# A change to a kernel

A Trainium2 kernel in raw Bass. Each change is traced through the code before it is run; then its result is given, and at the end why.

## The inputs

From the reference program:

~~~python
D_MODEL = 1024
BATCH = 1
SEQ = 512
DEPTH = 2
N_MIXERS = 2
N_GLA_LAYERS = (DEPTH + 1) // 2
N_SWA_LAYERS = DEPTH // 2
GLA_HEADS = 4
GLA_DK = D_MODEL // 2
GLA_DV = D_MODEL
GLA_HK = GLA_DK // GLA_HEADS
GLA_HV = GLA_DV // GLA_HEADS
GLA_GATE_RANK = 16
GLA_GATE_NORMALIZER = 16.0
GLA_CHUNK = 64
GLA_IN = 2 * GLA_DK + 2 * GLA_DV + GLA_GATE_RANK
SWA_HEAD_DIM = 64
SWA_Q_HEADS = D_MODEL // SWA_HEAD_DIM
SWA_GROUP = 8
SWA_KV_HEADS = SWA_Q_HEADS // SWA_GROUP
SWA_WINDOW = 128
SWA_BLOCK = SWA_WINDOW
SWA_IN = (SWA_Q_HEADS + 2 * SWA_KV_HEADS) * SWA_HEAD_DIM
D_FF = 4 * D_MODEL
NORM_EPS = 1e-6
POOL_WINDOWS = (2, 4, 8, 16)
POOL_GROUP = D_MODEL // 8
POOL_WIDTH = POOL_GROUP * len(POOL_WINDOWS)
SSM_D_INNER = D_MODEL
SSM_HEAD_DIM = 64
SSM_HEADS = SSM_D_INNER // SSM_HEAD_DIM
SSM_GROUPS = 2
SSM_STATE = 128
SSM_CONV = 4
SSM_CHUNK = 128
SSM_CONV_DIM = SSM_D_INNER + 2 * SSM_GROUPS * SSM_STATE
EVEN_IN = POOL_WIDTH + SSM_D_INNER + SSM_CONV_DIM + SSM_HEADS
def setup_inputs(seed=0):
    out = dict(first_inputs(seed))
    for name, value in second_inputs(seed + 1).items():
        if name != "x":
            out[name + "_2"] = value
    return out
def setup_inputs(seed=0):
    import zlib
    import numpy as np
    out = dict(_drawn_inputs(seed))
    spreads = {}
    factors = {'gla_b_gate_up': 8.0,
     'swa_sinks': 7.274,
     'pool_scale_2': 3.714,
     'conv_b_2': 8.0,
     'd_skip_2': 8.0,
     'ssm_norm_w_2': 4.522,
     'q_norm_w_2': 8.0,
     'kv_norm_w_2': 5.023,
     'fgate_b_2': 29.944}
    for name, (base, spread) in spreads.items():
        noise = np.random.default_rng([zlib.crc32(name.encode()), seed]).standard_normal(out[name].shape)
        drawn = base * np.exp(spread * noise) if base else spread * noise
        out[name] = __import__('jax').numpy.asarray(drawn.astype(out[name].dtype))
    for name, factor in factors.items():
        out[name] = (out[name] * factor).astype(out[name].dtype)
    return out
~~~

## The kernel

This version passes the check below. Parts that the changes do not touch are left out, as marked.

~~~python
import itertools
from contextlib import ExitStack
from dataclasses import dataclass
import numpy as np
import concourse.bass as bass
from concourse import mybir
F32 = mybir.dt.float32
F32R = mybir.dt.float32r
U32 = mybir.dt.uint32
BF16 = mybir.dt.bfloat16
ALU = mybir.AluOpType
ACT = mybir.ActivationFunctionType
# ... lines 13 to 26 left out
V_MIXPRE, V_MLPPRE, V_BQ, V_BK, V_BV, V_PSC, V_CW, V_CB, V_SN, V_QN, V_KN = 0, 16, 32, 40, 41, 42, 46, 94, 106, 114, 118
# ... lines 28 to 45 left out
    half = 16
# ... lines 47 to 58 left out
        self.sem, self.n, self.at = sem, 0, {}
    def tick(self, *key, by=1):
        self.n += by
        if key:
            self.at[key] = self.n
        return by
    def name(self, *key):
        self.at[key] = self.n
# ... lines 67 to 69 left out
    def wait_ge(self, sig, *key):
        value = sig.n if not key else sig.at[key] if self.counted else sig.at.get(key, 0)
        if self.passed.get(sig, 0) < value:
            self.passed[sig] = value
            self.e.wait_ge(sig.sem, value)
# ... lines 75 to 80 left out
def program(nc, d, out):
    with ExitStack() as ctx:
# ... lines 83 to 201 left out
        sc = Sig(ctx.enter_context(nc.semaphore("scalar_done")))
        ve = Sig(ctx.enter_context(nc.semaphore("vector_done")))
# ... lines 204 to 212 left out
        BA, BB = [0, 1, 2, 3], [4, 5, 6, 7]
# ... lines 214 to 221 left out
        def vcol(c):
            return VC[:, c:c + 1]
# ... lines 224 to 251 left out
        def weight_hi(e, w, i):
# ... lines 253 to 258 left out
            e.activation(WH[:, s, 0:n], WS[:, s, 0:n], ACT.Copy).then_inc(hi.sem, hi.tick(i))
# ... lines 260 to 323 left out
                    q.then_inc(mm.sem, mm.tick("used", i0 + kc))
                yield HEAD - 1
            k1 = nk - tail
            for kc in range(k0, k1):
                w.wait_ge(lo, i0 + kc)
                for half in range(2):
                    for at in ready(kc, half):
                        w.wait_ge(*at)
                n = count(kc)
                turns = [(kc, m) for m in range(n)]
                if late and kc < 2:
                    turns = ([(0, 0), (0, 1)], [(1, 0), (1, 1), (0, 2), (0, 3), (1, 2), (1, 3)])[kc]
                for k, m in turns:
                    if k == 0 and held.get(banks[m]):
                        w.wait_ge(*held[banks[m]])
                    q = three(k, m)
                    if k == nk - 1:
                        q.then_inc(mm.sem, mm.tick("done", name, m))
                    elif m == n - 1:
                        q.then_inc(mm.sem, mm.tick("used", i0 + k))
                if kc == nk - 1:
                    mm.name("used", i0 + kc)
                yield kc
            for m in range(count(k1) if tail else 0):
                for kc in range(k1, nk):
                    w.wait_ge(lo, i0 + kc)
                    for half in range(2):
                        for at in ready(kc, half):
                            w.wait_ge(*at)
                    if kc == 0 and held.get(banks[m]):
                        w.wait_ge(*held[banks[m]])
                    q = three(kc, m)
                    if kc == nk - 1:
                        q.then_inc(mm.sem, mm.tick("done", name, m))
                    elif m == count(kc) - 1:
                        q.then_inc(mm.sem, mm.tick("used", i0 + kc))
                yield "bank", m
            if tail:
                mm.name("used", i0 + nk - 1)
        def narrow(e, w, name, src, b, xs, ready, held):
            if name not in first:
                first[name] = i = len(stream)
                rows = src[:, :].rearrange("(k p) c -> p k c", p=P)
                stream.append([(0, 384, rows[:, :, 3072:3088], 0), (0, 384, rows[:, :, 3056:3088], 16),
                               (384, 80, src[0:P, 0:80])])
                beside.add(i)
            i = first[name]
            w.wait_ge(lo, i)
            w.wait_ge(*held[b])
            for kc in range(8):
                for half in range(2):
                    for at in ready(kc, half):
                        w.wait_ge(*at)
                for x in xs[kc]:
                    q = e.matmul(PS[b][:, :], WH[:, i % NS, 48 * kc:48 * kc + P], x, start=kc == 0 and x is xs[0][0],
                                 stop=kc == 7 and x is xs[7][1])
            q.then_inc(mm.sem, mm.tick("done", name, 0))
            mm.name("used", i)
        def run(steps):
            for _ in steps:
                pass
        def pe_feat(e, w, name, src, toks, half, banks, held, tiles=False):
            order = [(j, c, t) for j in range(4) for c in range(2) for t in range(2)]
            if tiles:
                order = [(j, c, t) for t in range(2) for j in range(3) for c in range(2)] + order[12:]
            for j, c, t in order:
                b = banks[j]
                if (c, t) == (0, 0) and held.get(b):
                    w.wait_ge(*held[b])
                w.wait_ge(*toks(2 * half + t), j // 2)
                q = e.transpose(PS[b][:, (2 * c + t) * P:(2 * c + t + 1) * P], src(2 * half + t, 2 * j + c), IDENT)
                if (c, t) == (1, 1):
                    q.then_inc(mm.sem, mm.tick("feat", name, half, j))
                    held[b] = (ve, "feat", name, half, 2 * j + 1)
        def act_feat(e, w, name, half, banks, gain, free, js=range(4)):
            hs = slice(256 * half, 256 * half + 256)
            for j in js:
                p = PS[banks[j]]
                w.wait_ge(mm, "feat", name, half, j)
                for at in free:
# ... lines 404 to 420 stand in the diff
                    e.tensor_tensor(AL[:, 2 * j:2 * j + 2, hs], p[:, :].rearrange("p (c n) -> p c n", c=2),
                                    AH[:, 2 * j:2 * j + 2, hs].bitcast(F32), ALU.subtract).then_inc(
                                        ve.sem, ve.tick("feat", name, half, 2 * j))
                    ve.name("feat", name, half, 2 * j + 1)
                else:
                    for c in range(2):
                        k = 2 * j + c
                        e.scalar_tensor_tensor(AL[:, k, hs], p[:, 256 * c:256 * c + 256], vcol(gain + k),
# ... lines 429 to 435 stand in the diff
        def dve_norm_mid(e, w, name, t):
            w.wait_ge(sc, "sq", name, t)
            e.tensor_scalar(stc(6, t), stc(5, t), 1.0 / D, 1e-6, ALU.mult, ALU.add).then_inc(
                ve.sem, ve.tick("ms", name, t))
        def pool_norm_mid(e, w, name, t):
            w.wait_ge(ve, "ms", name, t)
            e.tensor_tensor(stc(7, t), stc(6, t), CK[:, C_PW:C_PW + 1], ALU.pow).then_inc(
                po.sem, po.tick("rstd", name, t))
        def dve_norm_out(e, w, name, t):
            w.wait_ge(po, "rstd", name, t)
            for z in range(2) if t == 3 else [0]:
                c = slice(512 * z, 512 * z + 512) if t == 3 else slice(0, D)
                e.tensor_scalar(Y[:, t, c], X[:, t, c], stc(7, t), None, ALU.mult).then_inc(
                    ve.sem, ve.tick("hn", name, t, z))
            ve.name("hn", name, t, 1)
            ve.name("hn", name, t)
        def pe_rms_close(e, w, name, wsrc, nk, xs, ready, held, evict="sum", head=None, fill=None):
            for kc in gemm(e, w, name + ".0", "T", wsrc(0), nk, xs, BB, ready, held, head=head, late=fill is not None):
                if fill is not None:
                    fill(kc)
            for t in range(NT):
                held[BB[t]] = (ve, evict, name, t, 0)
            run(gemm(e, w, name + ".1", "T", wsrc(1), nk, xs, BA, ready, held, tail=TAIL))
            for t in range(NT):
                held[BA[t]] = (ve, evict, name, t, 1)
        def act_put(e, w, name, t, cg, b, other):
            if other is None:
                w.wait_ge(mm, "done", f"{name}.{cg}", t)
                w.wait_ge(sc)
                e.activation(JUNK[:, 0:512], PS[b][:, :], ACT.Square, accum_out=stc(cg, t)).then_inc(
                    sc.sem, sc.tick("psq", name, t, cg))
            else:
                w.wait_ge(ve, "sum", name, t, cg)
                w.wait_ge(sc)
                q = TB[:, t // 2, (t % 2) * 512:(t % 2) * 512 + 512]
                e.activation(JUNK[:, 0:512], q, ACT.Square, accum_out=stc(cg, t)).then_inc(
                    sc.sem, sc.tick("psq", name, t, cg))
        def dve_put(e, w, name, t, cg, b, other, w_row, wtok, part="both"):
            o, wr = Y[:, t, cg * 512:(cg + 1) * 512], w_row[:, cg * 512:(cg + 1) * 512]
            if other is None:
                w.wait_ge(sc, "psq", name, t, cg)
                w.wait_ge(*wtok)
                e.tensor_tensor(o, PS[b][:, :], wr, ALU.mult).then_inc(ve.sem, ve.tick("put", name, t, cg))
                return
            q = TB[:, t // 2, (t % 2) * 512:(t % 2) * 512 + 512]
            if part != "gain":
                ap, at = other(t, cg)
                w.wait_ge(mm, "done", f"{name}.{cg}", t)
                w.wait_ge(*at)
                if cg:
                    w.wait_ge(sc, "psq", name, t, 0)
                e.tensor_tensor(q, PS[b][:, :], ap, ALU.add).then_inc(ve.sem, ve.tick("sum", name, t, cg))
            if part == "sum":
                return
            w.wait_ge(ve, "sum", name, t, cg)
            w.wait_ge(*wtok)
            e.tensor_tensor(o, q, wr, ALU.mult).then_inc(ve.sem, ve.tick("put", name, t, cg))
        def dve_mean0(e, w, name, t):
            w.wait_ge(sc, "psq", name, t, 0)
            e.tensor_scalar(stc(2, t), stc(0, t), 1.0 / D, 1e-6, ALU.mult, ALU.add).then_inc(
                ve.sem, ve.tick("mean0", name, t))
        def dve_mean1(e, w, name, t):
            w.wait_ge(sc, "psq", name, t, 1)
            w.wait_ge(ve, "mean0", name, t)
            e.scalar_tensor_tensor(stc(3, t), stc(1, t), 1.0 / D, stc(2, t), ALU.mult, ALU.add).then_inc(
                ve.sem, ve.tick("mean", name, t))
        def pool_rstd(e, w, name, t):
            w.wait_ge(ve, "mean", name, t)
            e.tensor_tensor(stc(4, t), stc(3, t), CK[:, C_PW:C_PW + 1], ALU.pow).then_inc(
                po.sem, po.tick("prstd", name, t))
        def dve_add(e, w, name, t, by_halves=False):
            w.wait_ge(po, "prstd", name, t)
            w.wait_ge(ve, "put", name, t, 1)
            for z in range(2) if by_halves else [0]:
                c = slice(512 * z, 512 * z + 512) if by_halves else slice(0, D)
                e.scalar_tensor_tensor(X[:, t, c], Y[:, t, c], stc(4, t), X[:, t, c], ALU.mult, ALU.add).then_inc(
                    ve.sem, ve.tick("x", name, t, z))
            ve.name("x", name, t, 1)
            ve.name("x", name, t)
        def act_rms_close(e, w, name, nk, other, gain, normed, free, head=None):
# ... lines 516 to 532 left out
            if other is None:
                act_put(e, w, name, 3, 1, BA[3], other)
                act_feat(e, w, name, 0, BA, gain, free, [0])
            else:
                run(late)
                act_feat(e, w, name, 0, BA, gain, free, [0])
                act_put(e, w, name, 3, 1, BA[3], other)
            act_feat(e, w, name, 0, BA, gain, free, [1])
            next(late, None)
            sumsq(2)
            act_feat(e, w, name, 0, BA, gain, free, [2])
            sumsq(3)
            run(late)
            act_feat(e, w, name, 0, BA, gain, free, [3])
        def dve_rms_close(e, w, name, other, w_row, wtok, gain, normed, free, head=None):
# ... lines 548 to 567 left out
            if other is None:
                fit(3)
                dve_add(e, w, name, 2)
                dve_feat(e, w, name, 0, BA, gain, free, [0, 1])
# ... lines 572 to 574 left out
                dve_feat(e, w, name, 0, BA, gain, free, [2])
# ... lines 576 to 578 left out
            else:
                dve_put(e, w, name, 3, 1, BA[3], other, w_row, wtok, "sum")
                dve_add(e, w, name, 2)
                dve_put(e, w, name, 3, 1, BA[3], other, w_row, wtok, "gain")
                dve_mean1(e, w, name, 3)
                dve_feat(e, w, name, 0, BA, gain, free, [0])
# ... lines 585 to 587 left out
                dve_feat(e, w, name, 0, BA, gain, free, [1])
# ... lines 589 to 591 left out
                dve_feat(e, w, name, 0, BA, gain, free, [2])
            if normed:
                dve_norm_out(e, w, name, 3)
            dve_feat(e, w, name, 0, BA, gain, free, [3])
# ... lines 596 to 621 left out
        def dve_ln_put(e, w, name, t, cg, b, scale):
            o = X[:, t, cg * 512:(cg + 1) * 512]
            w.wait_ge(mm, "done", f"{name}.{cg}", t)
            if scale == 1.0:
                w.wait_ge(ve, "part", name, t, cg)
            e.scalar_tensor_tensor(o, o, scale, PS[b][:, :], ALU.mult, ALU.add).then_inc(
# ... lines 628 to 685 left out
        def dve_ln_close(e, w, name, b0, b1, scale, g, b_, gtok, free, last=False):
# ... lines 687 to 689 left out
            for t in range(NT):
                dve_ln_put(e, w, name, t, 0, b0[t], scale)
            for t in range(3):
                if t:
                    dve_ln_out(e, w, name, t - 1, b_)
                dve_ln_put(e, w, name, t, 1, b1[t], scale)
                dve_ln_var(e, w, name, t)
                dve_ln_centre(e, w, name, t, g, gtok)
            dve_ln_put(e, w, name, 3, 1, b1[3], scale)
            dve_ln_var(e, w, name, 3)
            if not last:
                dve_feat(e, w, name, 0, b1, None, free, range(2))
            dve_ln_out(e, w, name, 2, b_)
            dve_ln_centre(e, w, name, 3, g, gtok)
            if not last:
                dve_feat(e, w, name, 0, b1, None, free, [2])
            dve_ln_out(e, w, name, 3, b_)
            if not last:
                dve_feat(e, w, name, 0, b1, None, free, [3])
        def act_ln_close(e, w, name, nk, b1, free, last=False):
# ... lines 710 to 719 left out
            else:
# ... lines 721 to 723 left out
                e.activation(X[:, 2, :], X[:, 2, :], ACT.Copy, scale=ST[:, 78:79]).then_inc(
# ... lines 725 to 769 left out
        def act_mlp(e, w, name, gain, normed, head):
            for half in range(2):
# ... lines 772 to 788 left out
                if half:
                    act_rms_close(e, w, name, 16, mlp_part(name), gain, normed, [(mm, "done", name + ".1", 3)])
                    return
                for cg in range(2):
                    b = BA if cg else BB
                    run(weight_steps(weight_hi, e, w, f"{name}.dn{cg}", 16))
                    for t in range(NT):
                        w.wait_ge(mm, "done", f"{name}.dn{cg}", t)
                        e.activation(Y[:, t, cg * 512:(cg + 1) * 512], PS[b[t]][:, :], ACT.Copy).then_inc(
# ... lines 798 to 800 left out
        def dve_mlp(e, w, name, w_row, wtok, gain, normed, head):
# ... lines 802 to 814 left out
            dve_rms_close(e, w, name, mlp_part(name), w_row, wtok, gain, normed, [(mm, "done", name + ".1", 3)])
# ... lines 816 to 850 left out
        def act_ffn(e, w, name, o, head, gains, last):
            sets = itertools.cycle(ffn_banks(o))
            for part, (g0, g1) in enumerate(FFN):
                for g in range(g0, g1):
# ... lines 855 to 860 left out
                    for m in range(2):
# ... lines 862 to 870 left out
                        e.activation(HH[:, j, :], HT[:, k, :], ACT.Copy).then_inc(sc.sem, sc.tick("hid", name, n))
# ... lines 872 to 945 left out
        def pe_gla(e, w, held):
            def first_half():
# ... lines 948 to 952 left out
                for t in range(2):
                    w.wait_ge(ve if t else sc, "hn", "n0", t)
                    for j in range(4):
                        for c in range(2):
                            q = e.transpose(PS[BA[j]][:, (2 * c + t) * P:(2 * c + t + 1) * P], y_tile(t, 2 * j + c), IDENT)
                        if t:
                            q.then_inc(mm.sem, mm.tick("feat", "n0", 0, j))
                            held[BA[j]] = (ve, "feat", "n0", 0, 2 * j + 1)
            def second_half():
                pe_feat(e, w, "n0", y_tile, lambda t: (ve, "hn", "n0", t), 1, BA, held)
# ... lines 963 to 966 left out
            run(gemm(e, w, "gla.q", "F", cols(gw, 0, 512), 8, AHL, gA, feats("n0"), held, head=second_half))
            for h in range(4):
                held[gA[h]] = (ve, "q", h)
            narrow(e, w, "gla.r", gw, gB[0], AHL, feats("n0"), held)
# ... lines 971 to 980 left out
            for kc in gemm(e, w, "gla.k", "F", cols(gw, 512, 512), 8, AHL, gC, feats("n0"), held):
# ... lines 982 to 995 left out
            for kc in gemm(e, w, "gla.v0", "T", cols(gw, 1024, 512), 8, AHL, gA, feats("n0"), held):
# ... lines 997 to 1008 left out
            for kc in gemm(e, w, "gla.v1", "T", cols(gw, 1536, 512), 8, AHL, gB, feats("n0"), held):
# ... lines 1010 to 1051 left out
            for kc in gemm(e, w, "gla.g0", "T", cols(gw, 2048, 512), 8, AHL, gA, feats("n0"), held, tail=1):
# ... lines 1053 to 1059 left out
            for kc in gemm(e, w, "gla.g1", "T", cols(gw, 2560, 512), 8, AHL, gA, feats("n0"), held, tail=2):
# ... lines 1061 to 1076 left out
        def act_gla(e, w):
# ... lines 1078 to 1082 left out
            act_sumsq(e, w, "n0", 0)
            w.wait_ge(ld["x1"], 0)
            w.wait_ge(sc)
            e.activation(JUNK[:, 0:512], X[:, 1, 512:D], ACT.Square, accum_out=stc(5, 1)).then_inc(
                sc.sem, sc.tick("sq", "n0", 1))
            w.wait_ge(po, "rstd", "n0", 0)
            e.activation(Y[:, 0, :], X[:, 0, :], ACT.Copy, scale=stc(7, 0)).then_inc(sc.sem, sc.tick("hn", "n0", 0))
            for i in range(2):
                weight_hi(e, w, i)
            act_feat(e, w, "n0", 0, BA, V_MIXPRE, [], range(2))
# ... lines 1093 to 1095 left out
            act_sumsq(e, w, "n0", 3)
            for i in range(4, 6):
                weight_hi(e, w, i)
                act_feat(e, w, "n0", 0, BA, V_MIXPRE, [], [i - 2])
            act_feat(e, w, "n0", 1, BA, V_MIXPRE, [])
            run(weight_steps(weight_hi, e, w, "gla.q", 8))
            w.wait_ge(ld["const"], 0)
            e.activation(MB[:, 0:2 * P], SWAM, ACT.Copy).then_inc(sc.sem, sc.tick())
            w.wait_ge(ld["ident"], 0)
            e.activation(MB[:, 2 * P:3 * P], IDENT, ACT.Copy).then_inc(sc.sem, sc.tick("masks"))
            load(e, "gains0", (GB[:, 0, :], row(d["ln_mix_post"][0], D)), (GB[:, 1, :], row(d["ln_mlp_post"][0], D)))
            w.wait_ge(ld["gate_up"], 0)
            e.activation(gWG[:, :], gE[2], ACT.Copy).then_inc(sc.sem, sc.tick("gate_up"))
# ... lines 1109 to 1111 left out
            e.activation(gRK[0:16, :], PS[gB[0]][0:16, :], ACT.Copy).then_inc(sc.sem, sc.tick("rank"))
            w.wait_ge(sc, "rank")
            e.activation(gRK[64:80, :], gRK[0:16, :].bitcast(F32), ACT.Copy).then_inc(sc.sem, sc.tick("rank_again"))
            for kc in weight_steps(weight_hi, e, w, "gla.k", 8):
# ... lines 1116 to 1119 left out
                elif kc == 5:
                    for t in range(NT):
                        w.wait_ge(sc, "abs", t)
                        e.activation(gLN[:, t, :], gLN[:, t, :], ACT.Exp, scale=-1.0).then_inc(sc.sem, sc.tick("exp", t))
                elif kc == 6:
                    for t in range(NT):
                        w.wait_ge(sc, "exp", t)
                        e.activation(gLN[:, t, :], gLN[:, t, :], ACT.Ln, bias=1.0).then_inc(sc.sem, sc.tick("ln", t))
            for h in range(4):
                w.wait_ge(mm, "done", "gla.k", h)
                e.activation(gK[:, h, :], PS[gC[h]][:, :], ACT.Copy).then_inc(sc.sem, sc.tick("k", h))
            def decays(h):
                b, j = gB[h], [g_slot(h, k) for k in range(3)]
                w.wait_ge(mm, "cum", h)
                w.wait_ge(*g_slot_free(h, 0))
                e.activation(gE[j[0]], PS[b][:, :], ACT.Exp, scale=1.0 / 16).then_inc(sc.sem, sc.tick("dec", h))
                w.wait_ge(*g_slot_free(h, 1))
                e.activation(gE[j[1]], PS[b][:, :], ACT.Exp, scale=-1.0 / 16).then_inc(sc.sem, sc.tick("inv", h))
                w.wait_ge(ve, "last", h)
                e.activation(gBL[:, 1, h, :], gBL[:, 0, h, :], ACT.Exp, scale=1.0 / 16).then_inc(sc.sem, sc.tick("chunkdec", h))
                w.wait_ge(ve, "tocome", h)
                e.activation(gE[j[2]], gE[j[2]], ACT.Exp, scale=1.0 / 16).then_inc(sc.sem, sc.tick("end", h))
            for kc in weight_steps(weight_hi, e, w, "gla.v0", 8):
                if kc in DECAY_STEP:
                    decays(DECAY_STEP[kc])
            def values(cg, banks):
                for t in range(NT):
                    w.wait_ge(mm, "done", f"gla.v{cg}", t)
                    e.activation(Y[:, t, cg * 512:(cg + 1) * 512], PS[banks[t]][:, :], ACT.Copy).then_inc(
                        sc.sem, sc.tick("v", t, cg))
            values(0, gA)
            run(weight_steps(weight_hi, e, w, "gla.v1", 8))
            values(1, gB)
            w.wait_ge(sc)
            e.activation(JUNK[:, 0:16], JUNK[:, 0:16], ACT.Silu).then_inc(sc.sem, sc.tick())
            def squares(t):
                w.wait_ge(mm, "gout", t)
                for h in range(4):
                    w.wait_ge(sc)
                    e.activation(JUNK[:, 0:256], PS[gOUT[h]][:, (h % 2) * 256:(h % 2) * 256 + 256], ACT.Square,
                                 accum_out=ST[:, 80 + h:81 + h]).then_inc(sc.sem, sc.tick("gsq", t))
            def gate(t, cg):
                w.wait_ge(mm, "done", f"gla.g{cg}", t)
                e.activation(gG[:, t, cg * 512:(cg + 1) * 512], PS[gA[t]][:, :], ACT.Silu).then_inc(
                    sc.sem, sc.tick("gate", t, cg))
            for kc in weight_steps(weight_hi, e, w, "gla.g0", 7):
                if kc in (2, 5):
                    squares(kc // 4)
            for t in range(NT):
                gate(t, 0)
            run(weight_steps(weight_hi, e, w, "gla.g0", 8, 7))
            for kc in weight_steps(weight_hi, e, w, "gla.g1", 6):
                if kc in (2, 5):
                    squares(2 + kc // 4)
            for t in range(NT):
                gate(t, 1)
            act_feat(e, w, "gla.o", 0, gD, None, [(mm, "done", "gla.g1", 3)], range(2))
            run(weight_steps(weight_hi, e, w, "gla.g1", 8, 6))
            act_feat(e, w, "gla.o", 0, gD, None, [], range(2, 4))
            act_rms_close(e, w, "gla.out", 8, None, V_MLPPRE, True, [(mm, "done", "gla.out.1", 3)],
                          head=lambda: act_feat(e, w, "gla.o", 1, gD, None, []))
        def dve_gla(e, w):
            dve_norm_mid(e, w, "n0", 0)
            w.wait_ge(ld["x1"], 0)
            e.scalar_tensor_tensor(Y[:, 2, 0:512], X[:, 1, 0:512], 1.0, X[:, 1, 0:512], ALU.mult, ALU.mult,
                                   accum_out=stc(0, 1)).then_inc(ve.sem, ve.tick("sq1"))
            w.wait_ge(ve, "sq1")
            e.tensor_scalar(stc(2, 1), stc(0, 1), 1.0 / D, 1e-6, ALU.mult, ALU.add).then_inc(ve.sem, ve.tick("ms1"))
            w.wait_ge(sc, "sq", "n0", 1)
            w.wait_ge(ve, "ms1")
            e.scalar_tensor_tensor(stc(6, 1), stc(5, 1), 1.0 / D, stc(2, 1), ALU.mult, ALU.add).then_inc(
                ve.sem, ve.tick("ms", "n0", 1))
            w.wait_ge(mm, "vecs")
            e.tensor_copy(VC[:, :], PS[BB[0]][:, 0:NV]).then_inc(ve.sem, ve.tick("vecs"))
            dve_norm_out(e, w, "n0", 1)
            w.wait_ge(ld["x2"], 0)
            e.scalar_tensor_tensor(Y[:, 2, :], X[:, 2, :], 1.0, X[:, 2, :], ALU.mult, ALU.mult,
                                   accum_out=stc(5, 2)).then_inc(ve.sem, ve.tick("sq2"))
            w.wait_ge(ve, "sq2")
            e.tensor_scalar(stc(6, 2), stc(5, 2), 1.0 / D, 1e-6, ALU.mult, ALU.add).then_inc(
                ve.sem, ve.tick("ms", "n0", 2))
# ... lines 1201 to 1208 stand in the diff
            w.wait_ge(ld["rows"], 0)
            e.tensor_scalar(NSINK[:, :], ROWS[:, R_SINK:R_SINK + 16], -1.0, None, ALU.mult).then_inc(
                ve.sem, ve.tick("nsink"))
            for h in range(4):
                w.wait_ge(mm, "done", "gla.q", h)
                e.tensor_scalar(outer(gQX, h), halves(PS[gA[h]][:, :]), 128.0 ** -0.5, None, ALU.mult).then_inc(
                    ve.sem, ve.tick("q", h))
            w.wait_ge(sc, "gate_up")
            e.tensor_tensor(gWG[64:80, :], gE[2][64:80, :], gWG[64:80, :].bitcast(F32), ALU.subtract).then_inc(
                ve.sem, ve.tick("gate_up"))
            w.wait_ge(mm, "done", "gla.r", 0)
            w.wait_ge(po, "rank0")
            e.tensor_copy(gRK[96:112, :], PS[gB[0]][32:48, :]).then_inc(ve.sem, ve.tick())
            w.wait_ge(sc, "rank")
            e.tensor_tensor(gRK[32:48, :], PS[gB[0]][0:16, :], gRK[0:16, :].bitcast(F32), ALU.subtract).then_inc(
                ve.sem, ve.tick("rank"))
            for t in range(NT):
                w.wait_ge(mm, "gate", t)
                e.tensor_tensor(gLA[:, t, :], PS[gA[t]][:, :], ROWS[:, R_BG:R_BG + 512], ALU.add).then_inc(
                    ve.sem, ve.tick("gate", t))
            for t in range(NT):
                w.wait_ge(sc, "ln", t)
                e.scalar_tensor_tensor(gLA[:, t, :], gLA[:, t, :], 0.0, gLN[:, t, :], ALU.min, ALU.subtract).then_inc(
                    ve.sem, ve.tick("loga", t))
            for h in range(4):
                b3, j = PS[gB[h]][:, :].rearrange("p (n c) -> p n c", c=64), [g_slot(h, k) for k in range(3)]
                w.wait_ge(sc, "inv", h)
                e.tensor_copy(gBL[:, 0, h, :], b3[:, :, 63]).then_inc(ve.sem, ve.tick("last", h))
                w.wait_ge(ve, "last", h)
                w.wait_ge(*g_slot_free(h, 2))
                e.tensor_tensor(gE[j[2]].rearrange("p (n c) -> p n c", c=64),
                                gBL[:, 0, h, :].rearrange("p (n o) -> p n o", o=1).broadcast_to((P, 8, 64)), b3,
                                ALU.subtract).then_inc(ve.sem, ve.tick("tocome", h))
                w.wait_ge(sc, "k", h)
                w.wait_ge(ve, "loga", 3)
                e.tensor_tensor(outer(gKX, h), halves(gK[:, h, :]), halves(gE[j[1]]), ALU.mult).then_inc(
                    ve.sem, ve.tick("kinv", h))
                w.wait_ge(sc, "end", h)
                w.wait_ge(ve, "kinv", h)
                ka, kb = (halves(gK[:, h, :])[:, :, z, :] for z in range(2))
                ea, eb = (halves(gE[j[2]])[:, :, z, :] for z in range(2))
                e.tensor_tensor(gKX[:, h, :, 64:128], ka, ea, ALU.mult).then_inc(ve.sem, ve.tick("kcross", h))
                e.tensor_tensor(kb, kb, eb, ALU.mult).then_inc(ve.sem, ve.tick("kend", h))
                w.wait_ge(ve, "kcross", h)
                w.wait_ge(sc, "chunkdec", h)
                dec = gBL[:, 1, h, :].rearrange("p (t z) -> p t z", z=2)
                e.tensor_tensor(ka, gKX[:, h, :, 64:128], dec[:, :, 1:2].broadcast_to((P, NT, 64)), ALU.mult).then_inc(
                    ve.sem, ve.tick("kdec", h))
            dec = gBL[:, 1, :, :].rearrange("p h (t z) -> p h t z", z=2)
            e.tensor_tensor(gBL[:, 2, :, 0:4], dec[:, :, :, 0], dec[:, :, :, 1], ALU.mult).then_inc(ve.sem, ve.tick("tiledec"))
            for t in range(NT):
                w.wait_ge(mm, "kend", t)
                e.tensor_copy(gKE[:, t, :, :].rearrange("p h a -> p (h a)"), PS[gA[t]][:, :]).then_inc(
                    ve.sem, ve.tick("kendt", t))
            def scores(t):
                w.wait_ge(mm, "att", t)
                w.wait_ge(po, "zero")
                if t > 1:
                    w.wait_ge(mm, "gout", t - 2)
                e.copy_predicated(gAT[:, t % 2, :, :], tri_u, PS[gB[0]][:, :].rearrange("p (h c) -> p h c", h=4)).then_inc(
                    ve.sem, ve.tick("att", t))
            def state(t):
                for h in range(4):
                    o, pin = gS[:, h, :], PS[gB[1 + h // 2]][:, (h % 2) * 256:(h % 2) * 256 + 256]
                    w.wait_ge(mm, "state", t, h // 2)
                    if t == 0:
                        e.tensor_copy(o, pin).then_inc(ve.sem, ve.tick("state", t, h))
                        continue
                    w.wait_ge(ve, "tiledec")
                    w.wait_ge(ve, "state", t - 1, 3)
                    w.wait_ge(mm, "gout", t)
                    e.scalar_tensor_tensor(o, o, gBL[:, 2, h, t:t + 1], pin, ALU.mult, ALU.add).then_inc(
                        ve.sem, ve.tick("state", t, h))
            def mean_square(t):
                w.wait_ge(sc, "gsq", t)
                e.tensor_scalar(ST[:, 80:84], ST[:, 80:84], 1.0 / 256, 1e-6, ALU.mult, ALU.add).then_inc(
                    ve.sem, ve.tick("gms", t))
            def normed(t):
                w.wait_ge(po, "grstd", t)
                for h in range(4):
# ... lines 1289 to 1312 left out
            dve_feat(e, w, "gla.o", 0, gD, None, [(mm, "done", "gla.g1", 3)])
            dve_rms_close(e, w, "gla.out", None, GB[:, 0, :], (ld["gains0"], 0), V_MLPPRE, True,
                          [(mm, "done", "gla.out.1", 3)], head=lambda: dve_feat(e, w, "gla.o", 1, gD, None, []))
        def pool_gla(e, w):
            e.memset(gRK[:, :].bitcast(F32), 0.0).then_inc(po.sem, po.tick("rank0"))
            e.memset(gE[2], 0.0).then_inc(po.sem, po.tick("gate_up0"))
            for t in range(2):
                w.wait_ge(ld["ident"], 0)
                pool_norm_mid(e, w, "n0", t)
            for t in range(2, 4):
                pool_norm_mid(e, w, "n0", t)
            w.wait_ge(ve, "hn", "n0", 3)
# ... lines 1325 to 1354 left out
        class Group:
# ... lines 1356 to 1362 left out
            scale: float = 1.0
# ... lines 1364 to 1397 left out
        def pe_attention(e, w, A, held, steps, scores=True, rest=True):
            n, name = A.n, A.name
            for u in steps:
# ... lines 1401 to 1421 left out
                if not rest:
# ... lines 1423 to 1461 left out
        def act_attention(e, w, A, steps, exps=True, rest=True):
            n, name = A.n, A.name
            for u in steps:
                G = A.ends(u - 4)
                if G is not None and rest:
# ... lines 1467 to 1469 left out
                    e.activation(AH[:, G.c:G.c + 4, G.t * P:(G.t + 1) * P],
                                 PS[A.ob + G.i % 2][:, :].rearrange("p (c n) -> p c n", c=4), ACT.Copy).then_inc(
                                     sc.sem, sc.tick("put", name, G.i))
                v = u - 2
                if 0 <= v < n and rest:
                    for par in range(2):
# ... lines 1476 to 1481 left out
                        e.activation(o, PS[A.tb + par][:, 0:o.shape[1]], ACT.Copy).then_inc(
                            sc.sem, sc.tick("turned", name, v, par))
                if u < n and exps:
                    G, c, H = A.pairs[u]
                    W, gs, b = G.W, G.i % 3, A.sb + 2 * (u % 2)
                    for par in range(2):
# ... lines 1488 to 1491 left out
                        for i in range(H):
                            h = 2 * (c + i) + par
                            e.activation(S[:, i * W:(i + 1) * W], PS[b + par][:, i * W:(i + 1) * W], ACT.Exp,
                                         bias=SM[:, gs, 1, h:h + 1], scale=G.scale,
# ... lines 1496 to 1499 left out
        def dve_attention(e, w, A, steps, maxima=True, division=True, rest=True):
            n, name = A.n, A.name
            for u in steps:
                if u < n and maxima:
# ... lines 1504 to 1513 left out
                    if G.sink is not None:
# ... lines 1515 to 1517 left out
                        e.scalar_tensor_tensor(A.stats(u, 1), A.stats(u, 0), -G.scale, NSINK[:, hl], ALU.mult,
# ... lines 1519 to 1523 left out
                def copied(v):
                    if 0 <= v < n and rest and A.copier(v, 1) is ve:
# ... lines 1526 to 1549 left out
                if G is not None and rest:
# ... lines 1551 to 1564 left out
        def swa_group(t, kv):
# ... lines 1566 to 1573 left out
            return Group(t, 4 * kv, W, W, score, lambda h, kb: sV[:, k0 + kb, kv * 64:kv * 64 + 64], scale=0.125, sink=8 * kv, shared=True)
# ... lines 1575 to 1579 left out
        def pe_swa(e, w, held):
# ... lines 1581 to 1595 left out
            for kc in gemm(e, w, "swa.q1", "F", cols(sw, 512, 512), 8, AHL, BA, feats("mlp0"), held, tail=4, late=True):
# ... lines 1597 to 1600 left out
                elif kc == ("bank", 0):
                    held[BA[0]] = (ve, "swa.q", 4)
                    pe_attention(e, w, SWA, held, [2], rest=False)
                elif kc == ("bank", 2):
                    held[BA[1]] = (ve, "swa.q", 5)
                    pe_attention(e, w, SWA, held, [2], scores=False)
                    pe_attention(e, w, SWA, held, [3], rest=False)
# ... lines 1608 to 1616 left out
        def act_swa(e, w):
            act_feat(e, w, "mlp0", 1, BA, V_MIXPRE + 8, [])
# ... lines 1619 to 1639 left out
            e.activation(sVF, PS[BA[3]][:, :], ACT.Identity, bias=vcol(V_BV)).then_inc(sc.sem, sc.tick("swa.vf"))
# ... lines 1641 to 1645 left out
            act_attention(e, w, SWA, [2], rest=False)
# ... lines 1647 to 1650 left out
            act_attention(e, w, SWA, [3], rest=False)
# ... lines 1652 to 1660 left out
        def dve_swa(e, w):
            dve_feat(e, w, "mlp0", 1, BA, V_MIXPRE + 8, [])
# ... lines 1663 to 1682 left out
            dve_attention(e, w, SWA, [2], division=False, rest=False)
# ... lines 1684 to 1686 left out
            dve_attention(e, w, SWA, [3], maxima=False, rest=False)
            q_rest(1, [2])
            dve_attention(e, w, SWA, [3], division=False, rest=False)
# ... lines 1690 to 1703 left out
        def act_log1p(e, w, name, z, t1, u, ln):
# ... lines 1705 to 1707 left out
            e.activation(t1, t1, ACT.Exp, scale=-1.0).then_inc(sc.sem, sc.tick(name, "exp"))
            w.wait_ge(ve, name, "rest")
            e.activation(ln, u, ACT.Ln).then_inc(sc.sem, sc.tick(name, "ln"))
        def dve_log1p(e, w, name, t1, u, dd, ln):
# ... lines 1712 to 1716 left out
            e.tensor_tensor(dd, t1, dd, ALU.subtract).then_inc(ve.sem, ve.tick(name, "rest"))
# ... lines 1718 to 1740 left out
        def even_ready(kc, half):
            return [(ve, "mix", kc)] if kc < 4 else [(ve, "feat", "ssm", half, kc - 4)]
# ... lines 1743 to 1914 left out
        def act_even(e, w):
# ... lines 1916 to 1920 left out
            def pool_mix(g):
                w.wait_ge(mm, "mix", g)
                e.activation(ePH[:, g, :], PS[eA[g]][:, :], ACT.Copy, scale=vcol(V_PSC + g)).then_inc(
                    sc.sem, sc.tick("mix", g))
            def u_out(g):
# ... lines 1926 to 1928 left out
                e.activation(eSUM[0][:, 16:528], PS[eA[g]][:, :], ACT.Copy).then_inc(sc.sem, sc.tick("u", g))
# ... lines 1930 to 1941 left out
            def taps(c):
# ... lines 1943 to 1947 left out
                e.activation(eCV[:, c % 4, :], PS[conv_bank(c)][:, :], ACT.Identity, bias=vcol(V_CB + c),
                             scale=vcol(V_CW + 36 + c)).then_inc(sc.sem, sc.tick("tap", c))
# ... lines 1950 to 1957 left out
            e.activation(eAR[:, :], CK[0:96, 0:T], ACT.Copy, scale=0.0).then_inc(sc.sem, sc.tick("rows0"))
# ... lines 1959 to 2002 left out
            for kc in weight_steps(weight_hi, e, w, "ev.z1", 6):
                if kc == 1:
                    w.wait_ge(mm, "rows")
                    w.wait_ge(sc, "rows0")
                    e.activation(eAR[0:16, :], PS[eA[3]][0:16, :], ACT.Copy).then_inc(sc.sem, sc.tick("rows"))
                elif kc == 3:
                    for g in range(2):
                        w.wait_ge(mm, "cb", g)
                        e.activation(eCB[:, g, :, :].rearrange("p t n -> p (t n)"), PS[eA[g]][:, :], ACT.Copy).then_inc(
# ... lines 2012 to 2036 left out
        def dve_even(e, w):
            for t in range(NT):
                e.tensor_copy(MB[:, (3 + t) * P:(4 + t) * P], NEGM).then_inc(ve.sem, ve.tick("negm"))
            dve_feat(e, w, "mlp1", 1, BA, None, [])
# ... lines 2041 to 2059 left out
            def pool_mix(g):
                w.wait_ge(sc, "mix", g)
                e.scalar_tensor_tensor(ePL[:, g, :], PS[eA[g]][:, :], vcol(V_PSC + g), ePH[:, g, :].bitcast(F32), ALU.mult,
# ... lines 2063 to 2071 left out
            def taps(c):
                acc, p = eCV[:, c % 4, :], PS[conv_bank(c)]
                w.wait_ge(sc, "tap", c)
                for j in range(1, 4):
                    e.scalar_tensor_tensor(acc[:, j:T], p[:, 0:T - j], vcol(V_CW + 12 * (3 - j) + c), acc[:, j:T], ALU.mult,
# ... lines 2077 to 2199 left out
            for half in (1, 0):
                dve_feat(e, w, "ssm", half, eB, V_SN, [(mm, "y", 15)])
# ... lines 2202 to 2282 left out
        def pe_odd(e, w, held):
# ... lines 2284 to 2373 left out
            for kc in gemm(e, w, "odd.nope", "F", uq(0, 64), 4, AHL[0:4], oB2, lat(0), held, tail=2):
                if kc == ("bank", 0):
                    pe_attention(e, w, ODD, held, [2], rest=False)
# ... lines 2377 to 2385 left out
        def act_odd(e, w):
# ... lines 2387 to 2392 left out
            for kc in weight_steps(weight_hi, e, w, "odd.c", 8):
                if kc == 5:
                    w.wait_ge(mm, "f")
                    e.activation(oFR[:, :], CK[0:96, 0:T], ACT.Copy, scale=0.0).then_inc(sc.sem, sc.tick("frow0"))
                elif kc == 6:
                    w.wait_ge(mm, "frow")
                    w.wait_ge(sc, "frow0")
                    e.activation(oFR[0:8, :], PS[oB2[1]][0:8, :], ACT.Copy, scale=-1.0).then_inc(sc.sem, sc.tick("frow"))
# ... lines 2401 to 2411 left out
            for m in range(4):
                w.wait_ge(mm, "done", "odd.k", m)
                e.activation(oK[:, m, :], PS[oB2[m]][:, :], ACT.Copy).then_inc(sc.sem, sc.tick("ok", m))
            for kc in weight_steps(weight_hi, e, w, "odd.v", 8):
                if kc in LAT:
                    c, b = LAT[kc]
                    w.wait_ge(mm, "lat", c)
                    e.activation(AH[:, c, :], PS[b][:, :], ACT.Copy, scale=vcol(V_QN + c if c < 4 else V_KN + c - 4)).then_inc(
                        sc.sem, sc.tick("latf", c))
            for t in range(NT):
                w.wait_ge(mm, "done", "odd.v", t)
                e.activation(oV[:, t, :], PS[oB1[t]][:, :], ACT.Copy).then_inc(sc.sem, sc.tick("ov", t))
# ... lines 2424 to 2427 left out
            for m in range(2):
                w.wait_ge(mm, "done", "odd.rope", m)
                e.activation(oQR[:, m, :], PS[oB2[2 + m]][:, :], ACT.Copy, scale=96.0 ** -0.5).then_inc(
# ... lines 2431 to 2433 left out
            for t in range(NT):
                w.wait_ge(mm, "done", "odd.mv", t)
                e.activation(oMV[:, t, :], PS[oBK[t]][:, :], ACT.Copy).then_inc(sc.sem, sc.tick("mv", t))
            def nope(m):
                w.wait_ge(mm, "done", "odd.nope", m)
                for z in range(2):
                    e.activation(oMQ[0:64, 2 * m + z, :], PS[oB2[m]][64 * z:64 * z + 64, :], ACT.Copy,
                                 scale=96.0 ** -0.5).then_inc(sc.sem, sc.tick("nope", m))
# ... lines 2442 to 2446 left out
            act_attention(e, w, ODD, [2], rest=False)
# ... lines 2448 to 2454 left out
        def dve_odd(e, w):
            dve_feat(e, w, "ffn0", 1, BB, None, [])
# ... lines 2457 to 2494 left out
            for c, b in LAT.values():
                w.wait_ge(sc, "latf", c)
                e.scalar_tensor_tensor(AL[:, c, :], PS[b][:, :], vcol(V_QN + c if c < 4 else V_KN + c - 4),
# ... lines 2498 to 2512 left out
            dve_attention(e, w, ODD, [2], division=False, rest=False)
# ... lines 2514 to 2570 left out
        def scalar(e, w):
# ... lines 2572 to 2575 left out
            act_mlp(e, w, "mlp0", V_MIXPRE + 8, True, lambda: act_feat(e, w, "gla.out", 1, BA, V_MLPPRE, []))
# ... lines 2577 to 2586 left out
        def vector(e, w):
            dve_gla(e, w)
            dve_mlp(e, w, "mlp0", GB[:, 1, :], (ld["gains0"], 0), V_MIXPRE + 8, True,
                    lambda: dve_feat(e, w, "gla.out", 1, BA, V_MLPPRE, []))
            dve_swa(e, w)
            dve_mlp(e, w, "mlp1", GB[:, 1, :], (ld["gains1"], 0), None, False,
                    lambda: dve_feat(e, w, "swa.out", 1, BA, V_MLPPRE + 8, []))
            dve_even(e, w)
            dve_ffn(e, w, "ffn0", 0, lambda: dve_feat(e, w, "ev.out", 1, BA, None, []), (ld["ln_ffn0"], 0), False)
            dve_odd(e, w)
            dve_ffn(e, w, "ffn1", 1, lambda: dve_feat(e, w, "odd.out", 1, BB, None, []), (ld["ln_ffn1"], 0), True)
# ... lines 2598 to 2631 left out
        for engine in (tensor, scalar, vector, gpsimd, sync):
# ... lines 2633 to 2682 left out
~~~

## The check

Each version is built for the chip and then run in the instruction-level simulator with its race detector on. The run must end, and the outputs must be finite and agree with the reference within bounds. A version can fail by a data race, a semaphore race, a deadlock, NaN or inf, wrong values, a read of memory that it has not written, or a refusal by the build. The simulator fills memory that was never written with NaN and refuses most reads of bytes that still belong to an earlier tile.

## Change 1, to the kernel above

~~~diff
--- before.py
+++ after.py
@@ -404,17 +404,18 @@
                     w.wait_ge(*at)
                 if gain is None:
                     e.activation(AH[:, 2 * j:2 * j + 2, hs], p[:, :].rearrange("p (c n) -> p c n", c=2),
-                                 ACT.Copy).then_inc(sc.sem, sc.tick("feat", name, half, j))
+                                 ACT.Copy).then_inc(sc.sem, sc.tick("feat", name, half, 2 * j))
+                    sc.name("feat", name, half, 2 * j + 1)
                 else:
                     w.wait_ge(ve, "vecs")
                     for c in range(2):
                         e.activation(AH[:, 2 * j + c, hs], p[:, 256 * c:256 * c + 256], ACT.Copy,
-                                     scale=vcol(gain + 2 * j + c)).then_inc(sc.sem, sc.tick("feat", name, half, j))
+                                     scale=vcol(gain + 2 * j + c)).then_inc(sc.sem, sc.tick("feat", name, half, 2 * j + c))
         def dve_feat(e, w, name, half, banks, gain, free, js=range(4)):
             hs = slice(256 * half, 256 * half + 256)
             for j in js:
                 p = PS[banks[j]]
-                w.wait_ge(sc, "feat", name, half, j)
+                w.wait_ge(sc, "feat", name, half, 2 * j + 1)
                 for at in free:
                     w.wait_ge(*at)
                 if gain is None:
@@ -429,7 +430,7 @@
                                                AH[:, k, hs].bitcast(F32), ALU.mult, ALU.subtract).then_inc(
                                                    ve.sem, ve.tick("feat", name, half, k))
         def feats(name):
-            return lambda kc, half, rest=True: [(ve, "feat", name, half, kc) if rest else (sc, "feat", name, half, kc // 2)]
+            return lambda kc, half, rest=True: [(ve if rest else sc, "feat", name, half, kc)]
         def act_sumsq(e, w, name, t):
             w.wait_ge(sc)
             e.activation(JUNK[:, :], X[:, t, :], ACT.Square, accum_out=stc(5, t)).then_inc(sc.sem, sc.tick("sq", name, t))
@@ -1201,8 +1202,9 @@
             dve_feat(e, w, "n0", 0, BA, V_MIXPRE, [], range(2))
             dve_norm_out(e, w, "n0", 2)
             dve_norm_mid(e, w, "n0", 3)
+            dve_feat(e, w, "n0", 0, BA, V_MIXPRE, [], [2])
             dve_norm_out(e, w, "n0", 3)
-            dve_feat(e, w, "n0", 0, BA, V_MIXPRE, [], range(2, 4))
+            dve_feat(e, w, "n0", 0, BA, V_MIXPRE, [], [3])
             dve_feat(e, w, "n0", 1, BA, V_MIXPRE, [])
             e.tensor_tensor(PAIR[:, :], CK[0:96, C_ID:C_ID + 16], CK[0:96, C_ID + 32:C_ID + 48], ALU.add).then_inc(
                 ve.sem, ve.tick("pair"))
~~~

### Trace

1. The diff, in order.
- `act_feat`, `gain is None`: one activation writes AH chunks 2j and 2j+1. Its tick moves from key j to 2j, and `sc.name` gives 2j+1 the same value.
- `act_feat`, gained: two activations, ticked under 2j+c instead of both under j.
- `dve_feat`: its wait on `sc` moves from j to 2j+1.
- `feats`: the `rest=False` token moves from `kc // 2` to `kc`.
- `dve_gla`: `dve_feat` for j=2 of "n0" half 0 moves ahead of `dve_norm_out(..., 3)`; j=3 stays behind it. Bank BA[2], AH/AL chunks 4 and 5, Y[:, 3].

2. Do the increments still add up? Both forms tick once per activation, as before: one without a gain, two with. `sc.name` only records `self.at[key] = self.n` and increments nothing. The total on `sc` is unchanged; only the key table differs.

3. Does `dve_feat` still see both halves of the pair? With a gain and j=0, suppose `sc` stands at n. Chunk 0 gets n+1 under key 0 and chunk 1 gets n+2 under key 1. DVE waits for key 1, n+2, the value the old key 0 held after its second overwrite. For j=3 it waits on key 7, the last tick. Without a gain, keys 6 and 7 share a value. DVE therefore reads bank `banks[j]` and AH only after ACT's last access to both.

4. Is the looser PE token sound? For kc=4 with a gain, PE used to wait on key 2, meaning chunks 4 and 5. It now waits on key 4, meaning chunk 4 alone. What PE reads for that kc in that half is `AH[:, 4, hs]`, written by exactly the activation that ticks key 4. For kc=5 it waits on key 5. While PE reads chunk 4, ACT may be writing chunk 5: disjoint bytes. ScalarE is strict FIFO and the increment sits on the activation, so a count of n+1 covers chunk 4.

5. Can the earlier matmul write a bank ACT is still reading for chunk 2j+1? `pe_feat` and `first_half` set `held[b] = (ve, "feat", name, half, 2 * j + 1)`. Reuse of that bank waits for DVE's last feature of the pair, and DVE waits for ACT's last. That chain does not use the loosened token.

6. Could a reader keep the old key? The printed readers of `sc` "feat" are `dve_feat` and `feats`, both changed. `even_ready` and `held` use `ve`, whose keys were already per chunk. The body of `gemm`'s head and other left-out lines cannot be checked.

7. Does the moved `dve_feat` [2] create a cycle? DVE now needs `sc` "feat" n0, half 0, key 5 before it produces hn 3. ACT produces that after `act_sumsq(e, w, "n0", 3)`, `weight_hi(4)` and `act_feat` [2]. That activation needs `mm` "feat" n0 0 2, from `first_half` transposes of tiles 0 and 1, which wait on hn 0 and hn 1 only. hn 1 precedes the new call on DVE. `act_sumsq` 3 needs X[:, 3], not Y.

8. Could `weight_hi(4)` need hn 3 through a recycled weight slot? Its waits are left out. A slot freed by PE's "used" count of gla.q would need both token halves. Half 1 comes from `act_feat(e, w, "n0", 1, ...)`, which stands behind weight_hi 4 and 5 on ACT itself. With such a dependence the passing version would already hang, so weights 4 and 5 cannot rest on a gla.q release.

9. The Pool side: `pool_norm_mid` 3 waits for "ms" 3, issued by `dve_norm_mid` 3 ahead of the moved call, so rstd 3 does not wait on the features. Pool's later wait on hn 3 is merely met later. ACT's half-0 feature for j=2 needs nothing printed after that Pool wait.

10. Does delaying hn 3 block half 1? `pe_feat` half 1 waits for banks held by "feat" n0 0, then for tile tokens. BA[0] to BA[2] are now released before hn 3. BA[3] is released by [3] after hn 3, and hn 3 waits on nothing from half 1. No loop.

11. Data of the moved call: it writes AL chunks 4 and 5, half 0; `dve_norm_out` 3 reads X[:, 3] and stc(7, 3) and writes Y[:, 3]. They share nothing. "vecs" was ticked on DVE earlier. The `ve` values shift, but all are fetched by key, and `passed` compares values on one monotonic counter.

12. Weighing: no fault follows from the printed lines. The riskiest new access is PE's read of an even chunk while ACT still writes the odd one, closed by the per-chunk tick `2 * j + c`. The residual risk is a hidden reader of the old key or a hidden wait in `weight_hi`. The forecast is a pass.

Verdict before the run: it passes the check (chance of passing: 90 in 100).

### Result

The version passed the check.

## Why change 1 passed

A near version failed with a data race:

~~~text
PsumBankConflict: PSUM bank conflict (core 0): DVE READ(PS0) and the earlier Activation READ(PS0) both use PSUM bank 0, partitions 0-31, and nothing orders them: the earlier instruction is Activation instruction #10 and engine DVE is only synchronized with Activation instructions through #9.
Prior Instruction I-12864 : ACT Activation out=[dt.float32r@AH_49_set+512:[[4096, 128], [1, 256]]] in=[dt.float32@PS0_set+256:[[512, 128], [1, 256]], 0, dt.float32@VC_55_set+1:[[120, 128], [1, 1]], 0] func=ActivationFunctionType.Copy  update:S[scalar_done]++1
[cut]
~~~

From that version to this one:

~~~diff
--- before.py
+++ after.py
@@ -416,5 +416,5 @@
             for j in js:
                 p = PS[banks[j]]
-                w.wait_ge(sc, "feat", name, half, 2 * j)
+                w.wait_ge(sc, "feat", name, half, 2 * j + 1)
                 for at in free:
                     w.wait_ge(*at)
@@ -427,5 +427,4 @@
                     for c in range(2):
                         k = 2 * j + c
-                        w.wait_ge(sc, "feat", name, half, k)
                         e.scalar_tensor_tensor(AL[:, k, hs], p[:, 256 * c:256 * c + 256], vcol(gain + k),
                                                AH[:, k, hs].bitcast(F32), ALU.mult, ALU.subtract).then_inc(
~~~

The place most easily broken is DVE's entry into a bank that ACT reads twice. With a gain, `act_feat` issues two activations per j, both reading `PS[banks[j]]`: columns 0 to 255 for c=0, 256 to 511 for c=1. Once each ticks its own key, a DVE wait on key 2j covers only the first. The line that keeps order is `w.wait_ge(sc, "feat", name, half, 2 * j + 1)`, before any read of `p`.

The near version waited on `2 * j` there and on `k` inside the loop. DVE could then read the first half of the bank while ACT's second activation read the other half. The message shows it: DVE READ(PS0) against Activation #10, whose input is `PS0_set+256` and whose scale is column 1 of VC (c=1, j=0), with DVE "only synchronized with Activation instructions through #9", the c=0 activation.

The columns are disjoint and both accesses are reads, yet the PSUM page of the Trainium skill states that two engines on one bank and quadrant collide, reads against reads included. The message applies the same rule.

PE's looser token is safe: it guards `AH` in SBUF, one chunk per key, and the bank's reuse goes through `held[b] = (ve, "feat", name, half, 2 * j + 1)`.

On a chip. No chip run of this version is shown, and a pass in the simulator leaves that open.

The trace in hindsight. Step 3 decided it: for j=0 DVE waits for key 1, so it enters the bank after "ACT's last access to both". Step 5 closes bank reuse. The trace weighed the risk elsewhere: step 12 named PE's read of an even chunk, and the bank rule for two readers was never stated, though step 3's line covers it. Steps 6 and 8 leaned on left-out lines: other readers of the old keys, and `weight_hi`'s waits, where step 8 inferred from the passing version. The result settles both doubts for the simulator: no key was missing or too weak, and the moved `dve_feat` call made no deadlock.

When one completion key for a PSUM bank is split into one per half of its columns, on the same quadrants, check that another engine still waits for the last access to that bank and quadrant, even if both only read disjoint columns; the finer key is then safe only for consumers of the separate SBUF chunks.
